# A change to a kernel

A Trainium2 kernel in raw Bass. Each change is traced through the code before it is run; then its result is given, and at the end why.

## The inputs

From the reference program:

~~~python
D_MODEL = 1024
BATCH = 1
SEQ = 512
DEPTH = 1
MIX_WIDTH = D_MODEL
ATTN_WIDTH = MIX_WIDTH // 2
POOL_WIDTH = MIX_WIDTH - ATTN_WIDTH
N_DIFF_HEADS = 4
DIFF_HEAD_DIM = ATTN_WIDTH // (2 * N_DIFF_HEADS)
DIFF_VALUE_DIM = 2 * DIFF_HEAD_DIM
ROT_DIM = DIFF_HEAD_DIM // 4
ROPE_THETA = 500000.0
Q_BLOCK = 128
POOL_WINDOWS = (2, 4, 8, 16)
N_POOL_GROUPS = len(POOL_WINDOWS)
POOL_GROUP_DIM = POOL_WIDTH // N_POOL_GROUPS
IN_COLS = 3 * ATTN_WIDTH + POOL_WIDTH
N_EXPERT_GROUPS = 4
EXPERTS_PER_GROUP = 8
N_EXPERTS = N_EXPERT_GROUPS * EXPERTS_PER_GROUP
TOP_K_IN_GROUP = 2
D_EXPERT = D_MODEL // 2
MOE_BLOCK = 128
RMS_EPS = 1e-6
N_MOD = 6
DEPTH_2 = 2
F32 = jnp.float32
GDN_HEADS = 6
GDN_DK = 64
GDN_DV = 64
GDN_CONV = 5
GDN_CHUNK = 64
GDN_QK_W = GDN_HEADS * GDN_DK
GDN_W = GDN_HEADS * GDN_DV
GDN_QKV_W = 2 * GDN_QK_W + GDN_W
MLA_HEADS = 6
MLA_NOPE = 64
MLA_ROPE = 32
MLA_V = 64
MLA_Q_RANK = 192
MLA_KV_RANK = 128
MLA_QBLOCK = 128
ROPE_THETA_2 = 10000.0
RWKV_HEADS = 4
def setup_inputs(seed=0):
    out = dict(first_inputs(seed))
    for name, value in second_inputs(seed + 1).items():
        if name != "x":
            out[name + "_2"] = value
    return out
def setup_inputs(seed=0):
    import zlib
    import numpy as np
    out = dict(_drawn_inputs(seed))
    spreads = {}
    factors = {'norm1_g': 8.0,
     'lambda_q1': 64.0,
     'lambda_k1': 7.563,
     'lambda_q2': 5.569,
     'lambda_k2': 8.0,
     'subln_g': 8.0,
     'pool_scale': 3.464,
     'norm2_g': 7.787,
     'b_router_group': 8.0,
     'b_router_expert': 8.0,
     'gdn_norm_g_2': 6.115,
     'mla_q_norm_g_2': 8.0,
     'mla_kv_norm_g_2': 8.0,
     'rwkv_w2_2': 3.186,
     'rwkv_a0_2': 3.741,
     'rwkv_k_k_2': 6.19,
     'rwkv_k_a_2': 5.74,
     'rwkv_ln_g_2': 6.559,
     'rwkv_ln_b_2': 7.101,
     'final_norm_g_2': 8.146}
    for name, (base, spread) in spreads.items():
        noise = np.random.default_rng([zlib.crc32(name.encode()), seed]).standard_normal(out[name].shape)
        drawn = base * np.exp(spread * noise) if base else spread * noise
        out[name] = jnp.asarray(drawn.astype(out[name].dtype))
    for name, factor in factors.items():
        out[name] = (out[name] * factor).astype(out[name].dtype)
    return out
~~~

## The kernel

This version passes the check below. Parts that the changes do not touch are left out, as marked.

~~~python
from contextlib import ExitStack
import numpy as np
import concourse.bass as bass
# ... lines 4 to 9 stand in the diff
P = 128
T = 512
D = 1024
KD = D // P
TT = T // P
UNIT = 4096
SLOTS = 6
EPS = 1e-6
# ... lines 18 to 23 stand in the diff
def _cols(table, spec):
    at = 0
# ... lines 26 to 31 left out
R1 = {}
# ... lines 33 to 39 stand in the diff
QK_M = NOPE + ROPE
CHUNK = P
# ... lines 42 to 52 left out
def take(eng, sem, value=1):
    eng.wait_ge(sem, value)
    eng.sem_clear(sem)
class Chain:
    def __init__(self, eng, sem):
        self.eng, self.sem, self.n = eng, sem, 0
    def __call__(self, ins):
        self.n += 1
        ins.then_inc(self.sem, 1)
        self.eng.wait_ge(self.sem, self.n)
    def mark(self, ins):
        self.n += 1
        ins.then_inc(self.sem, 1)
    def wait(self):
        self.eng.wait_ge(self.sem, self.n)
    def reset(self):
        if self.n:
            self.eng.wait_ge(self.sem, self.n)
            self.eng.sem_clear(self.sem)
        self.n = 0
def build(nc, xT_d, par1, row1, cn, invcnt, w_ada, w_in, w_pool, w_out, w_rg, w_re, w_gate, w_up, w_down,
          w2, out, debug=None):
    ctx = ExitStack()
    with ctx:
        def sb(name, shape, dt=F32):
            return ctx.enter_context(nc.sbuf_tensor(name, shape, dt))
        sems = {}
        def sem(name):
# ... lines 81 to 92 stand in the diff
        arena = sb("arena", [P, ARENA])
        ring = arena[:, 0:SLOTS * UNIT].rearrange("p (s n) -> p s n", s=SLOTS)
        c_sb = sb("c_sb", [P, N_CN])
        p1 = sb("p1", [P, N_P1])
        r1 = sb("r1", [P, N_R1])
        mod = sb("mod", [P, 48])
        small = sb("small", [P, 512])
        work = arena[:, SLOTS * UNIT:SLOTS * UNIT + 13000]
        bank = [ctx.enter_context(nc.psum_tensor(f"bank{i}", [P, 512], F32)) for i in range(8)]
        for_act = [sem(f"for_act{i}") for i in range(8)]
        for_dve = [sem(f"for_dve{i}") for i in range(8)]
        bank_free = [sem(f"bank_free{i}") for i in range(8)]
        slot_full = [sem(f"slot_full{i}") for i in range(SLOTS)]
        slot_free = [sem(f"slot_free{i}") for i in range(SLOTS)]
        def const(name, rows=P):
            a, b = CN[name]
            return c_sb[0:rows, a:b]
# ... lines 110 to 112 left out
        ident, ones, blk = const("ident"), const("ones"), const("blk")
# ... lines 114 to 134 left out
        ar.at = att0
# ... lines 136 to 141 left out
        rs = sb("rs", [P, T])
# ... lines 143 to 148 left out
        rw = Area(att0)
        lg, ohg, m_g = rw(TT, 36), rw(TT, 4), rw(TT, 1)
        rt_t, rt_i, rt_big = rw(TT, 8), rw(TT, 1), rw(4, 8)
# ... lines 152 to 164 stand in the diff
            return w_in[0, :, n * 512:(n + 1) * 512].rearrange("(k p) n -> p k n", p=P)
# ... lines 166 to 171 left out
        def slot(n, k=8):
            return ring[:, n % SLOTS, :].rearrange("p (k n) -> p k n", k=k)
# ... lines 174 to 182 left out
        def const2(name, rows=P):
# ... lines 184 to 245 left out
        m_wuq, m_wukv = la(2, 576), la(768)
        m_gate = la(2, T)
        def sp_second(sp):
# ... lines 249 to 255 stand in the diff
                    src, c, w = (w_in2, *UNITS2[n]) if n < 8 else (w_out2, 512 * (n - 8), 512)
                    src = src[bass.ds(l, 1), :, c:c + w].rearrange("a (k p) n -> p (a k) n", p=P)
                    sp.dma_start(slot2(n), src).then_inc(slot_full[n % 2], 16)
                take(sp, sem("par_free"))
                sp.dma_start(p2, w2["par"][bass.ds(l, 1)].rearrange("a p n -> p (a n)")).then_inc(sem("par_full"), 16)
                sp.dma_start(row2, w2["row"][bass.ds(l, 1), :].to_broadcast([P, 24])).then_inc(sem("par_full"), 16)
                for n in range(5):
                    unit(n)
# ... lines 264 to 276 stand in the diff
            sp.dma_start(out.rearrange("(k p) t -> p k t", p=P), hT[:]).then_inc(sem("out_stored"), 16)
            sp.wait_ge(sem("out_stored"), 16)
        def pe_second(pe, sumsq):
# ... lines 280 to 349 left out
            with pe.Fori(0, LAYERS) as l:
                sumsq(1, KD, 0)
                for i in range(9):
                    n, b = i // 3, i % 2
# ... lines 354 to 360 stand in the diff
                for t in range(TT):
                    for k in range(KD):
                        m = pe.matmul(bank[2][:, t * 24:(t + 1) * 24], hT[:, k, ts(t)], slot2(2)[:, k, 384:408],
# ... lines 364 to 380 left out
                for d in range(2):
                    for ht in range(3):
# ... lines 383 to 395 left out
                        for s in range(2):
                            take(pe, sem(f"R_full{s}"))
                            Y = g_TA[:, 4 + s, :]
# ... lines 399 to 402 left out
                        for s in range(2):
                            Y = g_TA[:, 4 + s, :]
# ... lines 405 to 419 left out
                    norm_over_heads()
# ... lines 421 to 427 stand in the diff
                        for b, lo in ((0, 0), (1, 64)):
# ... lines 429 to 433 left out
                    for ct in range(2):
# ... lines 435 to 461 left out
                        for s in range(2):
                            h = 2 * ct + s
                            Y = r_TA[:, 4 + s, :]
# ... lines 465 to 477 left out
                    take(pe, sem("y_full"))
# ... lines 479 to 484 left out
                for b, c, w, rows in ((0, 0, 128, 0), (1, 128, 64, 0), (2, 192, 128, 0), (3, 320, 32, 64)):
                    take(pe, bank_free[b])
                    column(b, 5, c, w, rows).then_inc(for_act[b], 1)
                sumsq(4, 2, 0, rows=[P, 64])
                sumsq(5, 1, 0)
                take(pe, sem("raw_full"))
# ... lines 491 to 497 stand in the diff
                    take(pe, bank_free[b])
                    pe.matmul(bank[b][0:QK_M, :], m_wuq[:, 0, h * QK_M:(h + 1) * QK_M], m_cq[:, 0, :], start=True, stop=False)
# ... lines 500 to 537 left out
                for i in range(8):
                    n, b = 6 + i // 4, i % 2
                    if i % 4 == 0:
# ... lines 541 to 547 stand in the diff
                        take(pe, slot_full[n % 2], 16)
# ... lines 549 to 554 left out
        def act_second(act, chain):
# ... lines 556 to 587 left out
            with act.Fori(0, LAYERS) as l:
# ... lines 589 to 674 left out
                        take(act, sem("ta_free"))
# ... lines 676 to 749 left out
                for i in range(8):
                    take(act, sem(f"sg_free{i % 2}"))
                    move(i % 2, m_gate[:, i % 2, :], bank[i % 2][:, :], ACT.Silu)
                    act.sem_inc(sem(f"sg_full{i % 2}"), 1)
                    if i % 4 == 3:
                        act.sem_inc(slot_free[(6 + i // 4) % 2], 1)
                chain.reset()
            take(act, sem("norm_in_full"))
            for i in range(KD):
# ... lines 759 to 765 stand in the diff
                pool.sem_inc(sem("pool_here"), 1)
# ... lines 767 to 792 left out
        def dve_second(dve, chain):
# ... lines 794 to 833 left out
            def recurrence(d, n_heads, u0, U, S, next_state, first_tile, add):
                nt = n_heads // 2
                for n in range(TT):
# ... lines 837 to 853 left out
                    src = bank[1][:, 0:nt * P].rearrange("p (h n) -> p h n", h=nt)
                    if add:
                        chain(dve.tensor_tensor(dst, dst, src, ALU.add))
                    else:
# ... lines 858 to 865 stand in the diff
            chain(dve.tensor_scalar(ang, ang, const2("invf")[R96], None, ALU.mult))
# ... lines 867 to 881 left out
            with dve.Fori(0, LAYERS) as l:
                take(dve, sem("par_full"), 32)
# ... lines 884 to 890 stand in the diff
# ... lines 891 to 998 left out
                        chain(dve.tensor_tensor_scan(L, const2("reset"), SG, 0.0, ALU.mult, ALU.add))
# ... lines 1000 to 1019 left out
                            dve.sem_inc(sem("ta_free"), 1)
# ... lines 1021 to 1054 left out
                        dve.sem_inc(sem("ta_free"), 1)
                dve.sem_inc(sem("ta_free"), 1)
                for i in range(2):
                    y = mix[:, 6 + i, :]
                    dve.sem_inc(sem("y_full"), 1)
# ... lines 1060 to 1108 left out
                for i in range(8):
# ... lines 1110 to 1116 stand in the diff
                    chain(dve.tensor_tensor(xT[:, m_, :], xT[:, m_, :], bank[b][:, :], ALU.add))
                    dve.sem_inc(bank_free[b], 1)
                    if m_ % 4 == 3:
                        dve.sem_inc(slot_free[(8 + m_ // 4) % 2], 1)
                dve.sem_inc(sem("par_free"), 1)
# ... lines 1122 to 1127 left out
        block = ctx.enter_context(nc.Block())
        @block.sync
        def _(sp):
            for n, u in enumerate(units):
                take(sp, slot_free[n % SLOTS])
# ... lines 1133 to 1151 stand in the diff
            for b in range(8):
                pool.sem_inc(bank_free[b], 1)
            for s in range(SLOTS):
                pool.sem_inc(slot_free[s], 1)
# ... lines 1156 to 1164 stand in the diff
                pool.sem_inc(sem(f"wT_free{j}"), 1)
            pool.memset(u_pad, 0.0).then_inc(sem("pad_zero"), 1)
# ... lines 1167 to 1172 stand in the diff
            def sumsq(b, tiles, n0, mat=ones, rows=None):
# ... lines 1174 to 1183 left out
            def modulation(first, n_units, b, ring_at):
                take(pe, bank_free[b])
                for n in range(n_units):
                    s = (ring_at + n) % SLOTS
                    take(pe, slot_full[s], 16)
                    for m in range(4):
                        col = (n * 4 + m)
                        for k in range(KD):
                            mm = pe.matmul(bank[b][:, col:col + 1], slot(s)[:, k, m * P:(m + 1) * P],
# ... lines 1193 to 1291 left out
                pe.wait_ge(sem("pooled"), g + 1)
# ... lines 1293 to 1295 left out
            for n in range(2):
                s = (16 + n) % SLOTS
                take(pe, slot_full[s], 16)
                for m in range(4):
                    b = 4 + m
                    take(pe, bank_free[b])
                    for k in range(KD):
                        mm = pe.matmul(bank[b][:, :], slot(s)[:, k, m * P:(m + 1) * P], mixT[:, k, :],
                                       start=(k == 0), stop=(k == KD - 1))
                    mm.then_inc(for_dve[b], 1)
                pe.wait_ge(sem("x_mixed"), 4 * n + 4)
                pe.sem_inc(slot_free[s], 1)
# ... lines 1308 to 1311 left out
            for t in range(TT):
                for k in range(KD):
# ... lines 1314 to 1350 stand in the diff
        def _(act):
            chain = Chain(act, sem("act_chain"))
            act.dma_start(p1[:], par1).then_inc(sem("params_loaded"), 16)
            act.dma_start(c_sb[:], cn).then_inc(sem("params_loaded"), 16)
            act.dma_start(r1[:], row1.to_broadcast([P, N_R1])).then_inc(sem("params_loaded"), 16)
# ... lines 1356 to 1454 left out
            for k in range(KD):
                act.wait_ge(sem("scaled"), KD + k + 1)
# ... lines 1457 to 1479 stand in the diff
        @block.vector
        def _(dve):
            chain = Chain(dve, sem("dve_chain"))
# ... lines 1483 to 1486 left out
            dve.tensor_reduce(small[:, 16:18], lam_p, AX.X, ALU.add).then_inc(sem("args_full"), 1)
# ... lines 1488 to 1563 left out
                dve.tensor_copy(u_pad[:, g, 0:T], pool_a[:, into, 0:T]).then_inc(sem("pooled"), 1)
                dve.wait_ge(sem("pooled"), g + 1)
# ... lines 1566 to 1576 left out
            iota = const("iota").rearrange("p (a b) -> p a b", a=1)
# ... lines 1578 to 1593 left out
            first_max(e_in2, 8, oh2, m_2)
            chain(dve.tensor_tensor(rt_arg.rearrange("p (t n) -> p t n", t=TT)[:, :, 0:4], gl, m_g.to_broadcast([P, TT, 4]), ALU.subtract))
# ... lines 1596 to 1643 stand in the diff
                chain(dve.scalar_tensor_tensor(xT[:, k, :], xT[:, k, :], par("final_g", k), rs[:], ALU.mult, ALU.mult))
            dve_second(dve, chain)
def constants():
    c = np.zeros((P, N_CN), np.float32)
    def put(name, a):
        c[:a.shape[0], CN[name][0]:CN[name][0] + a.shape[1]] = a
# ... lines 1650 to 1659 left out
    for o in (0, 64):
        cos[o:o + half] = np.cos(ang).T; cos[o + half:o + rot] = np.cos(ang).T
        sin[o:o + half] = np.sin(ang).T; sin[o + half:o + rot] = np.sin(ang).T
        for i in range(half):
# ... lines 1664 to 1670 stand in the diff
    ic = np.stack([1.0 / (np.clip(pos + w - 1 - w // 2 + 1, 0, T) - np.clip(pos - w // 2, 0, T)) for w in POOL_W])
    return c, ic.astype(np.float32)
def constants2():
    c = np.zeros((P, N_C2), np.float32)
    def put(name, a):
        c[:a.shape[0], C2[name][0]:C2[name][0] + a.shape[1]] = a
# ... lines 1677 to 1686 left out
    put("reset", np.tile((np.arange(T) % CHUNK != 0).astype(np.float32), (P, 1)))
# ... lines 1688 to 1704 left out
    par, row = [], []
# ... lines 1706 to 1726 left out
    def put(name, a):
        a = np.ascontiguousarray(a)
        arrays[name] = a
        return nc.dram_tensor(name, a.shape, mybir.dt.from_np(a.dtype), kind="ExternalInput").ap()
# ... lines 1731 to 1744 left out
~~~

## The check

Each version is built for the chip and then run in the instruction-level simulator with its race detector on. The run must end, and the outputs must be finite and agree with the reference within bounds. A version can fail by a data race, a semaphore race, a deadlock, NaN or inf, wrong values, a read of memory that it has not written, or a refusal by the build. The simulator fills memory that was never written with NaN and refuses most reads of bytes that still belong to an earlier tile.

## Change 1, to the kernel above

~~~diff
--- before.py
+++ after.py
@@ -4,6 +4,7 @@
 from concourse import mybir
 F32 = mybir.dt.float32
 I32 = mybir.dt.int32
+U32 = mybir.dt.uint32
 ALU = mybir.AluOpType
 ACT = mybir.ActivationFunctionType
 AX = mybir.AxisListType
@@ -18,6 +19,9 @@
 DEBUG = []
 HEADS, HD = 4, 64
 E_GROUPS, E_PER, N_EXP, FE = 4, 8, 32, 512
+N_MORE = 7
+N_BLK = N_EXP + N_MORE
+NO_SLOT = 1 << 20
 POOL_W = (2, 4, 8, 16)
 POOL_PAD = 8
 P1 = {}
@@ -33,7 +37,7 @@
 N_R1 = _cols(R1, [("lambda", 256), ("b_router", 36)])
 CN = {}
 N_CN = _cols(CN, [("ident", 128), ("ones", 128), ("blk", 128), ("rotA", 128), ("cosA", 512), ("sinA", 512),
-                  ("iota", 8), ("scal", 8)])
+                  ("iota", 32), ("scal", 8), ("lt", 128), ("tok", 12)])
 LAYERS = 2
 GH, MH, RH, GD = 6, 6, 4, 64
 NOPE, ROPE = 64, 32
@@ -81,12 +85,16 @@
             if name not in sems:
                 sems[name] = ctx.enter_context(nc.semaphore(name))
             return sems[name]
-        for late, early in (("xy_full0", "hid_full0"), ("xy_full1", "hid_full1"), ("v_full0", "hid_full2"),
-                            ("v_full1", "hid_full3"), ("t_full0", "comb_full0"), ("t_full1", "comb_full1"),
+        for late, early in (("xy_full0", "hid_full0"), ("xy_full1", "hid_full1"), ("v_full0", "hidT_full0"),
+                            ("v_full1", "hidT_full1"), ("pad_free0", "wgt_free0"), ("pad_free1", "wgt_free1"),
+                            ("pad_full0", "xt_full0"), ("pad_full1", "xt_full1"), ("R_full0", "y_full0"),
+                            ("R_full1", "y_full1"),
                             ("d_args0", "max_full01"), ("d_args1", "max_full11"), ("d_full0", "slot_full2"),
                             ("d_full1", "slot_full3"), ("cb_full0", "slot_full4"), ("cb_full1", "slot_full5")):
             sems[late] = sem(early)
-        comb_d = nc.dram_tensor("comb_scratch", (N_EXP, T), F32).ap()
+        h_d = nc.dram_tensor("h_scratch", (T, D), F32).ap()
+        y_d = nc.dram_tensor("y_scratch", (2 * T, D), F32).ap()
+        slot_d = nc.dram_tensor("slot_scratch", (N_BLK * P, 4), I32).ap()
         xT = sb("xT", [P, KD, T])
         hT = sb("hT", [P, KD, T])
         ARENA = 39300
@@ -152,13 +160,28 @@
         e_in, e_in2, oh1, oh2, m_1, m_2 = rw(TT, 8), rw(TT, 8), rw(TT, 8), rw(TT, 8), rw(TT, 1), rw(TT, 1)
         rt_arg, rt_exp = rw(TT * 5), rw(TT * 5)
         rt_s = rw(3, TT, 1)
-        comb_tok = rw(TT, N_EXP)
-        comb_row = rs
         am = Area()
-        yacc = am(KD, T)
-        hid = [am(4, T) for _ in range(2)]
-        comb_bc = [am(1, T) for _ in range(2)]
-        sg = am(2, T)
+        h_tok = am(4, D)
+        am.at = 0
+        X = [am(D) for _ in range(2)]
+        XT = [am(KD, P) for _ in range(2)]
+        sg = am(2, 512)
+        hid = am(2, 512)
+        hidT = am(2, 512)
+        Yb = [am(D) for _ in range(2)]
+        assert am.at <= 11000
+        am.at = 11000
+        info = am(N_BLK, 4).bitcast(I32)
+        cur = [am(4).bitcast(I32) for _ in range(2)]
+        rows = am(2, TT, 4).bitcast(I32)
+        dest = am(2, TT).bitcast(U32)
+        meta = am(8).bitcast(I32)
+        M1, M2, Ms = am(TT, N_EXP), am(TT, N_EXP), am(TT, N_EXP)
+        posn, prod = am(TT, N_EXP), am(TT, N_EXP)
+        cnt, nblk, ends, base = am(N_EXP), am(N_EXP), am(N_EXP), am(N_EXP)
+        dst_f, more_f = am(2, TT), am(8)
+        more_t = am(N_MORE, N_EXP)
+        y_tok = arena[:, 0:2 * TT * D].rearrange("p (t k d) -> p t k d", t=TT, k=2)
         def ada_unit(n):
             return w_ada[0, :, n * 512:(n + 1) * 512].rearrange("(k p) n -> p k n", p=P)
         def in_unit(n):
@@ -249,7 +272,7 @@
             take(sp, sem("go_sp"))
             sp.dma_start(c2, w2["cn"]).then_inc(sem("const2_full"), 16)
             pos = w2["positions"].to_broadcast([P, T])
-            sp.dma_start(hT[:, 7, :].bitcast(I32), pos).then_inc(sem("pos_full"), 16)
+            sp.dma_start(hT[:, 7, :].bitcast(I32), pos).then_inc(sem("const2_full"), 16)
             with sp.Fori(0, LAYERS) as l:
                 def unit(n):
                     take(sp, slot_free[n % 2])
@@ -264,13 +287,13 @@
                 take(sp, sem("go_sp"))
                 for lo, name in ((0, "rwkv_w2"), (64, "rwkv_a2")):
                     sp.dma_start(r_w[lo:lo + 64], w2[name][bass.ds(l, 1)].rearrange("a e k n -> k (a e) n"))\
-                      .then_inc(sem("lora_full"), 16)
+                      .then_inc(sem("small_w_full"), 16)
                 unit(5)
                 take(sp, sem("go_sp"))
                 uq = w2["mla_w_uq"][bass.ds(l, 1)]
-                sp.dma_start(m_wuq[:, 0, :], uq[:, 0:P, :].rearrange("a k n -> k (a n)")).then_inc(sem("latent_full"), 16)
-                sp.dma_start(m_wuq[0:64, 1, :], uq[:, P:192, :].rearrange("a k n -> k (a n)")).then_inc(sem("latent_full"), 16)
-                sp.dma_start(m_wukv, w2["mla_w_ukv"][bass.ds(l, 1)].rearrange("a k n -> k (a n)")).then_inc(sem("latent_full"), 16)
+                sp.dma_start(m_wuq[:, 0, :], uq[:, 0:P, :].rearrange("a k n -> k (a n)")).then_inc(sem("small_w_full"), 16)
+                sp.dma_start(m_wuq[0:64, 1, :], uq[:, P:192, :].rearrange("a k n -> k (a n)")).then_inc(sem("small_w_full"), 16)
+                sp.dma_start(m_wukv, w2["mla_w_ukv"][bass.ds(l, 1)].rearrange("a k n -> k (a n)")).then_inc(sem("small_w_full"), 16)
                 for n in range(6, 10):
                     unit(n)
             sp.wait_ge(sem("done"), 1)
@@ -354,7 +377,7 @@
                     if i % 3 == 0:
                         take(pe, slot_full[n % 2], 16)
                     if i == 0:
-                        take(pe, sem("h2_full"), KD)
+                        take(pe, sem("tiles_full"), KD)
                     take(pe, bank_free[b])
                     column(b, n, (i % 3) * P, P).then_inc(for_act[b], 1)
                 take(pe, bank_free[2])
@@ -421,7 +444,7 @@
                 for i in range(2):
                     take(pe, sem("v_ch_full"))
                     to_tokens(4 + i, r_f[:, 4 + i, :])
-                take(pe, sem("lora_full"), 32)
+                take(pe, sem("small_w_full"), 32)
                 take(pe, sem("wa_full"))
                 for e in range(2):
                     for ct in range(2):
@@ -491,7 +514,7 @@
                 take(pe, bank_free[3])
                 pe.matmul(bank[3][64:96, :], const2("rotM")[64:96, 64:96], m_kr[64:96, 0, :], start=True, stop=True)\
                   .then_inc(for_dve[3], 1)
-                take(pe, sem("latent_full"), 48)
+                take(pe, sem("small_w_full"), 48)
                 take(pe, sem("latent_in_full"), 2)
                 for h in range(MH):
                     b = h % 2
@@ -541,7 +564,7 @@
                         take(pe, slot_full[n % 2], 16)
                     take(pe, bank_free[b])
                     column(b, n, (i % 4) * P, P).then_inc(for_act[b], 1)
-                take(pe, sem("gated_full"), KD)
+                take(pe, sem("tiles_full"), KD)
                 for m_ in range(8):
                     n, b = 8 + m_ // 4, 4 + m_ % 4
                     if m_ % 4 == 0:
@@ -759,7 +782,7 @@
                 square(xT[:, i, :], i % 2)
             root(1, 1.0 / D, last=1)
         def pool_second(pool):
-            for name in ("par_free", "pad_free0", "pad_free1", "R_free0", "R_free1", "ta_free"):
+            for name in ("par_free", "R_free0", "R_free1", "ta_free"):
                 pool.sem_inc(sem(name), 1)
             chain = Chain(pool, sem("pool_chain"))
             def meet():
@@ -858,8 +881,7 @@
                         chain(dve.tensor_copy(dst, src))
                     dve.sem_inc(bank_free[1], 1)
             meet()
-            dve.wait_ge(sem("const2_full"), 16)
-            dve.wait_ge(sem("pos_full"), 16)
+            dve.wait_ge(sem("const2_full"), 32)
             R96 = slice(0, QK_M)
             ang, turns = hT[R96, 0, :], hT[R96, 1, :]
             chain(dve.tensor_copy(ang, hT[R96, 7, :].bitcast(I32)))
@@ -884,7 +906,7 @@
                 take(dve, sem("rs_full"))
                 for k in range(KD):
                     dve.scalar_tensor_tensor(hT[:, k, :], xT[:, k, :], par2("norm_g", k), rs[:], ALU.mult,
-                                             ALU.mult).then_inc(sem("h2_full"), 1)
+                                             ALU.mult).then_inc(sem("tiles_full"), 1)
                 for i in range(2):
                     chain(dve.memset(pads[i][:, 0:2], 0.0))
                     chain(dve.memset(pads[i][:, 2 + T:4 + T], 0.0))
@@ -1110,7 +1132,7 @@
                     take(dve, sem(f"sg_full{i % 2}"))
                     chain(dve.tensor_tensor(mix[:, i, :], mix[:, i, :], m_gate[:, i % 2, :], ALU.mult))
                     dve.sem_inc(sem(f"sg_free{i % 2}"), 1)
-                    dve.sem_inc(sem("gated_full"), 1)
+                    dve.sem_inc(sem("tiles_full"), 1)
                 for m_ in range(8):
                     b = 4 + m_ % 4
                     take(dve, for_dve[b])
@@ -1133,19 +1155,25 @@
                 sp.dma_start(slot(n), u).then_inc(slot_full[n % SLOTS], 16)
                 if n == 0:
                     sp.dma_start(xT[:], xT_d.rearrange("(k p) t -> p k t", p=P)).then_inc(sem("x_loaded"), 16)
+            def expert_weights(e_j, e, ring_at):
+                for i, (w, k) in enumerate(((w_gate, 8), (w_up, 8), (w_down, 4))):
+                    take(sp, slot_free[ring_at + i])
+                    src = w[0].rearrange("(i j) d n -> i j d n", j=1 if e_j is None else 2)
+                    src = src[bass.ds(e, 1), 0 if e_j is None else e_j].rearrange("a (k p) n -> p (a k) n", p=P)
+                    sp.dma_start(slot(ring_at + i, k), src).then_inc(slot_full[ring_at + i], 16)
             with sp.Fori(0, N_EXP // 2) as pair:
                 for j in range(2):
-                    for i, (w, k) in enumerate(((w_gate, 8), (w_up, 8), (w_down, 4))):
-                        s = 3 * j + i
-                        take(sp, slot_free[s])
-                        src = w[0].rearrange("(i j) d n -> i j d n", j=2)[bass.ds(pair, 1), j].rearrange(
-                            "a (k p) n -> p (a k) n", p=P)
-                        sp.dma_start(slot(s, k), src).then_inc(slot_full[s], 16)
-                    take(sp, sem(f"comb_free{j}"))
-                    if j == 0:
-                        sp.wait_ge(sem("comb_stored"), 16)
-                    row = comb_d.rearrange("(i j) t -> i j t", j=2)[bass.ds(pair, 1), j, :]
-                    sp.dma_start(comb_bc[j][:, 0, :], row.to_broadcast([P, T])).then_inc(sem(f"comb_full{j}"), 16)
+                    expert_weights(j, pair, 3 * j)
+            sp.wait_ge(sem("routed"), 2)
+            n_more = sp.value_load(meta[0:1, 7:8], min_val=0, max_val=N_MORE)
+            with sp.Fori(0, N_MORE) as m:
+                with sp.If(m < n_more):
+                    expert = sp.value_load(meta[0:1, bass.ds(m, 1)], min_val=0, max_val=N_EXP - 1)
+                    expert_weights(None, expert, 0)
+            sp.wait_ge(sem("y_stored"), 1)
+            for t in range(TT):
+                sp.dma_start(y_tok[:, t], y_d[2 * t * P:2 * (t + 1) * P, :].rearrange("(p k) d -> p k d", k=2))\
+                  .then_inc(sem("y_loaded"), 16)
             sp_second(sp)
         @block.gpsimd
         def _(pool):
@@ -1156,9 +1184,8 @@
             for name in ("rs_free",):
                 pool.sem_inc(sem(name), 1)
             for j in range(2):
-                pool.sem_inc(sem(f"comb_free{j}"), 1)
                 pool.sem_inc(sem(f"sg_free{j}"), 1)
-                pool.sem_inc(sem(f"hid_free{j}"), 1)
+                pool.sem_inc(sem(f"x_free{j}"), 2)
                 pool.sem_inc(sem(f"sq_free{j}"), 1)
                 pool.sem_inc(sem(f"probs_free{j}"), 1)
                 pool.sem_inc(sem(f"wgt_free{j}"), 1)
@@ -1167,6 +1194,59 @@
             pool.wait_ge(sem("scores_done"), 1)
             for g in range(4):
                 pool.dma_start(inv_c[:, g, :], invcnt[g:g + 1, :].to_broadcast([P, T])).then_inc(sem("inv_loaded"), 16)
+            pchain = Chain(pool, sem("pool_chain"))
+            pool.wait_ge(sem("pooled"), 1)
+            pchain(pool.memset(info, NO_SLOT))
+            pool.dma_start(slot_d.rearrange("(s b) c -> s b c", s=P), info).then_inc(sem("slot_table"), 16)
+            pool.wait_ge(sem("slot_table"), 16)
+            pool.wait_ge(sem("routed"), 1)
+            for k in range(2):
+                for t in range(TT):
+                    pool.indirect_dma_start(
+                        slot_d, bass.IndirectOffsetOnAxis(ap=dest[:, k, t:t + 1], axis=0), rows[:, k, t, :], None,
+                        bounds_check=N_BLK * P - 1, oob_is_err=False).then_inc(sem("slot_table"), 16)
+            pool.wait_ge(sem("slot_table"), 16 + 16 * 2 * TT)
+            pool.dma_start(info, slot_d.rearrange("(b s) c -> s b c", s=P)).then_inc(sem("slot_table"), 16)
+            pool.wait_ge(sem("slot_table"), 32 + 16 * 2 * TT)
+            pool.wait_ge(sem("h_stored"), 16 * TT)
+            for j in range(2):
+                pchain(pool.memset(X[j], 0.0))
+            def gather(j, block, first=False):
+                if not first:
+                    take(pool, sem(f"ys_done{j}"), 16)
+                pool.sem_inc(sem(f"yb_free{j}"), 1)
+                take(pool, sem(f"x_free{j}"), 2)
+                pchain(pool.tensor_copy(cur[j], info[:, block, :].rearrange("p a c -> p (a c)") if not isinstance(block, int)
+                                        else info[:, block, :]))
+                pool.indirect_dma_start(
+                    X[j], None, h_d, bass.IndirectOffsetOnAxis(ap=cur[j][:, 0:1].bitcast(U32), axis=0),
+                    bounds_check=T - 1, oob_is_err=False).then_inc(sem(f"x_full{j}"), 16)
+            def scatter(j):
+                take(pool, sem(f"y_full{j}"))
+                pool.indirect_dma_start(
+                    y_d, bass.IndirectOffsetOnAxis(ap=cur[j][:, 1:2].bitcast(U32), axis=0), Yb[j], None,
+                    bounds_check=2 * T - 1, oob_is_err=False).then_inc(sem(f"ys_done{j}"), 16)
+            gather(0, 0, first=True)
+            gather(1, 1, first=True)
+            scatter(0)
+            pchain.reset()
+            with pool.Fori(0, N_EXP // 2 - 1) as pair:
+                for j in range(2):
+                    gather(j, bass.ds(2 * pair + 2 + j, 1))
+                    scatter(1 - j)
+                pchain.reset()
+            scatter(1)
+            pool.wait_ge(sem("routed"), 2)
+            n_more = pool.value_load(meta[0:1, 7:8], min_val=0, max_val=N_MORE)
+            pchain.reset()
+            with pool.Fori(0, N_MORE) as m:
+                with pool.If(m < n_more):
+                    gather(0, bass.ds(m + N_EXP, 1))
+                    scatter(0)
+                    pchain.reset()
+            for j in range(2):
+                pool.wait_ge(sem(f"ys_done{j}"), 16)
+            pool.sem_inc(sem("y_stored"), 1)
             pool_second(pool)
         @block.tensor
         def _(pe):
@@ -1314,37 +1394,77 @@
                     mm = pe.matmul(bank[0][:, t * 36:(t + 1) * 36], hT[:, k, t * P:(t + 1) * P], w_router[:, k, :],
                                    start=(k == 0), stop=(k == KD - 1))
             mm.then_inc(for_dve[0], 1)
-            pe.wait_ge(sem("comb_ready"), 1)
-            take(pe, bank_free[1])
             for t in range(TT):
-                mm = pe.transpose(bank[1][0:N_EXP, t * P:(t + 1) * P], comb_tok[:, t, :], ident)
-            mm.then_inc(for_act[1], 1)
-            with pe.Fori(0, N_EXP // 2) as pair:
+                for c in range(2):
+                    b = 1 + c
+                    take(pe, bank_free[b])
+                    for k in range(4):
+                        mm = pe.transpose(bank[b][:, k * P:(k + 1) * P], hT[:, 4 * c + k, t * P:(t + 1) * P], ident)
+                    mm.then_inc(for_act[b], 1)
+            pe.wait_ge(sem("choices_full"), 1)
+            take(pe, bank_free[0])
+            for t in range(TT):
+                for i in range(t):
+                    pe.matmul(bank[0][:, t * N_EXP:(t + 1) * N_EXP], ones, Ms[:, i, :], start=(i == 0), stop=False)
+                pe.matmul(bank[0][:, t * N_EXP:(t + 1) * N_EXP], const("lt"), Ms[:, t, :], start=(t == 0), stop=True)
+            for t in range(TT):
+                mm = pe.matmul(bank[0][:, TT * N_EXP:(TT + 1) * N_EXP], ones, Ms[:, t, :], start=(t == 0), stop=(t == TT - 1))
+            mm.then_inc(for_dve[0], 1)
+            def turn_inputs(j):
+                take(pe, sem(f"x_full{j}"), 16)
+                for c, reader in ((0, for_act), (1, for_dve)):
+                    take(pe, bank_free[c])
+                    for k in range(4):
+                        mm = pe.transpose(bank[c][:, k * P:(k + 1) * P], X[j][:, (4 * c + k) * P:(4 * c + k + 1) * P], ident)
+                    mm.then_inc(reader[c], 1)
+            def gate_up(j, ring_at):
+                take(pe, sem(f"xt_full{j}"), 2)
+                for i, reader in ((0, for_act), (1, for_dve)):
+                    take(pe, slot_full[ring_at + i], 16)
+                    take(pe, bank_free[2 + i])
+                    for k in range(KD):
+                        mm = pe.matmul(bank[2 + i][:, :], XT[j][:, k, :], slot(ring_at + i)[:, k, :], start=(k == 0),
+                                       stop=(k == KD - 1))
+                    mm.then_inc(reader[2 + i], 1)
+            def down(j, ring_at):
+                take(pe, sem(f"hid_full{j}"))
+                take(pe, bank_free[4])
+                for f in range(4):
+                    mm = pe.transpose(bank[4][:, f * P:(f + 1) * P], hid[:, j, f * P:(f + 1) * P], ident)
+                mm.then_inc(for_act[4], 1)
+                take(pe, slot_full[ring_at + 2], 16)
+                take(pe, sem(f"hidT_full{j}"))
+                for c in range(2):
+                    take(pe, bank_free[5 + c])
+                    for f in range(4):
+                        mm = pe.matmul(bank[5 + c][:, :], hidT[:, j, f * P:(f + 1) * P],
+                                       slot(ring_at + 2, 4)[:, f, c * 512:(c + 1) * 512], start=(f == 0), stop=(f == 3))
+                    mm.then_inc(for_act[5 + c], 1)
+            turn_inputs(0)
+            with pe.Fori(0, N_EXP // 2 - 1) as pair:
                 for j in range(2):
-                    g_s, u_s, d_s = 3 * j, 3 * j + 1, 3 * j + 2
-                    take(pe, slot_full[g_s], 16)
-                    take(pe, slot_full[u_s], 16)
-                    for f in range(4):
-                        for w, s in ((0, g_s), (1, u_s)):
-                            b = 2 * w + f % 2
-                            take(pe, bank_free[b])
-                            for k in range(KD):
-                                mm = pe.matmul(bank[b][:, :], slot(s)[:, k, f * P:(f + 1) * P], hT[:, k, :],
-                                               start=(k == 0), stop=(k == KD - 1))
-                            mm.then_inc((for_act, for_dve)[w][b], 1)
-                    take(pe, slot_full[d_s], 16)
-                    for m in range(KD):
-                        b = 4 + m % 4
-                        take(pe, bank_free[b])
-                        for f in range(4):
-                            if m == 0:
-                                take(pe, sem(f"hid_full{f}"))
-                                if f == 3:
-                                    pe.sem_inc(slot_free[g_s], 1)
-                                    pe.sem_inc(slot_free[u_s], 1)
-                            mm = pe.matmul(bank[b][:, :], slot(d_s, 4)[:, f, m * P:(m + 1) * P], hid[j][:, f, :],
-                                           start=(f == 0), stop=(f == 3))
-                        mm.then_inc(for_dve[b], 1)
+                    gate_up(j, 3 * j)
+                    turn_inputs(1 - j)
+                    down(j, 3 * j)
+            gate_up(0, 0)
+            turn_inputs(1)
+            down(0, 0)
+            gate_up(1, 3)
+            down(1, 3)
+            pe.wait_ge(sem("routed"), 2)
+            n_more = pe.value_load(meta[0:1, 7:8], min_val=0, max_val=N_MORE)
+            with pe.Fori(0, N_MORE) as m:
+                with pe.If(m < n_more):
+                    turn_inputs(0)
+                    gate_up(0, 0)
+                    down(0, 0)
+            pe.wait_ge(sem("y_summed"), TT)
+            for d in range(KD):
+                b = d % 4
+                take(pe, bank_free[b])
+                for t in range(TT):
+                    mm = pe.transpose(bank[b][:, t * P:(t + 1) * P], y_tok[:, t, 0, d * P:(d + 1) * P], ident)
+                mm.then_inc(for_dve[b], 1)
             sumsq(1, KD, 0)
             pe_second(pe, sumsq)
         @block.scalar
@@ -1457,23 +1577,62 @@
                 act.activation(hT[:, k, :], hT[:, k, :], ACT.Identity, bias=mod[:, 24 + k:25 + k]).then_inc(sem("h_ready"), 1)
             take(act, sem("args_full"))
             act.activation(rt_exp, rt_arg, ACT.Exp).then_inc(sem("func_full"), 1)
-            take(act, for_act[1])
-            chain(act.activation(comb_row[0:N_EXP, :], bank[1][0:N_EXP, :], ACT.Copy))
-            act.sem_inc(bank_free[1], 1)
-            act.dma_start(comb_d, comb_row[0:N_EXP, :]).then_inc(sem("comb_stored"), 16)
+            for t in range(TT):
+                for c in range(2):
+                    b = 1 + c
+                    take(act, for_act[b])
+                    chain(act.activation(h_tok[:, t, c * 512:(c + 1) * 512], bank[b][:, :], ACT.Copy))
+                    act.sem_inc(bank_free[b], 1)
+                act.dma_start(h_d[t * P:(t + 1) * P, :], h_tok[:, t, :]).then_inc(sem("h_stored"), 16)
+            act.wait_ge(sem("h_stored"), 16 * TT)
+            def turned(j):
+                take(act, for_act[0])
+                chain(act.activation(XT[j][:, 0:4, :].rearrange("p k n -> p (k n)"), bank[0][:, :], ACT.Copy))
+                act.sem_inc(bank_free[0], 1)
+                act.sem_inc(sem(f"xt_full{j}"), 1)
+                act.sem_inc(sem(f"x_free{j}"), 1)
+            def gated(j, ring_at):
+                take(act, for_act[2])
+                take(act, sem(f"sg_free{j}"))
+                chain(act.activation(sg[:, j, :], bank[2][:, :], ACT.Silu))
+                act.sem_inc(bank_free[2], 1)
+                act.sem_inc(slot_free[ring_at], 1)
+                act.sem_inc(sem(f"sg_full{j}"), 1)
+            def downed(j, ring_at):
+                take(act, for_act[4])
+                chain(act.activation(hidT[:, j, :], bank[4][:, :], ACT.Copy))
+                act.sem_inc(bank_free[4], 1)
+                act.sem_inc(sem(f"hidT_full{j}"), 1)
+                take(act, sem(f"yb_free{j}"))
+                for c in range(2):
+                    take(act, for_act[5 + c])
+                    chain(act.activation(Yb[j][:, c * 512:(c + 1) * 512], bank[5 + c][:, :], ACT.Copy))
+                    act.sem_inc(bank_free[5 + c], 1)
+                act.sem_inc(slot_free[ring_at + 2], 1)
+                act.sem_inc(sem(f"y_full{j}"), 1)
+            turned(0)
             chain.reset()
-            with act.Fori(0, N_EXP // 2) as pair:
+            with act.Fori(0, N_EXP // 2 - 1) as pair:
                 for j in range(2):
-                    for f in range(4):
-                        b = f % 2
-                        take(act, for_act[b])
-                        take(act, sem(f"sg_free{f % 2}"))
-                        chain(act.activation(sg[:, f % 2, :], bank[b][:, :], ACT.Silu))
-                        act.sem_inc(bank_free[b], 1)
-                        act.sem_inc(sem(f"sg_full{f % 2}"), 1)
+                    gated(j, 3 * j)
+                    turned(1 - j)
+                    downed(j, 3 * j)
                 chain.reset()
+            gated(0, 0)
+            turned(1)
+            downed(0, 0)
+            gated(1, 3)
+            downed(1, 3)
+            chain.reset()
+            act.wait_ge(sem("routed"), 2)
+            n_more = act.value_load(meta[0:1, 7:8], min_val=0, max_val=N_MORE)
+            with act.Fori(0, N_MORE) as m:
+                with act.If(m < n_more):
+                    turned(0)
+                    gated(0, 0)
+                    downed(0, 0)
+                    chain.reset()
             act.wait_ge(sem("x_moe"), 8)
-            act.wait_ge(sem("comb_stored"), 16)
             squares(lambda i: xT[:, i, :], KD)
             inverse_root(1, 1.0 / D)
             act_second(act, chain)
@@ -1596,48 +1755,94 @@
             dve.tensor_tensor(rt_arg.rearrange("p (t n) -> p t n", t=TT)[:, :, 4:5], m_2, m_1, ALU.subtract).then_inc(sem("args_full"), 1)
             take(dve, sem("func_full"))
             ex = rt_exp.rearrange("p (t n) -> p t n", t=TT)
-            den, w1, w2 = rt_s[:, 0], rt_s[:, 1], rt_s[:, 2]
+            den, w1, w2_ = rt_s[:, 0], rt_s[:, 1], rt_s[:, 2]
             chain(dve.tensor_reduce(den, ex[:, :, 0:4], AX.X, ALU.add))
             chain(dve.tensor_scalar(w1, ex[:, :, 4:5], 1.0, None, ALU.add))
             chain(dve.tensor_tensor(w1, w1, den, ALU.mult))
             chain(dve.reciprocal(w1, w1))
-            chain(dve.tensor_tensor(w2, w1, ex[:, :, 4:5], ALU.mult))
-            chain(dve.tensor_tensor(oh1, oh1, w1.to_broadcast([P, TT, 8]), ALU.mult))
-            chain(dve.tensor_tensor(oh2, oh2, w2.to_broadcast([P, TT, 8]), ALU.mult))
-            chain(dve.tensor_tensor(oh1, oh1, oh2, ALU.add))
-            for g in range(4):
-                chain(dve.tensor_tensor(comb_tok[:, :, 8 * g:8 * g + 8], oh1, ohg[:, :, g:g + 1].to_broadcast([P, TT, 8]), ALU.mult))
-            dve.sem_inc(sem("comb_ready"), 1)
-            chain(dve.memset(yacc, 0.0))
+            chain(dve.tensor_tensor(w2_, w1, ex[:, :, 4:5], ALU.mult))
+            for M, oh in ((M1, oh1), (M2, oh2)):
+                for g in range(4):
+                    chain(dve.tensor_tensor(M[:, :, 8 * g:8 * g + 8], oh, ohg[:, :, g:g + 1].to_broadcast([P, TT, 8]), ALU.mult))
+            chain(dve.tensor_tensor(Ms, M1, M2, ALU.add))
+            dve.sem_inc(sem("choices_full"), 1)
+            take(dve, for_dve[0])
+            chain(dve.tensor_copy(posn, bank[0][:, 0:TT * N_EXP].rearrange("p (t e) -> p t e", t=TT)))
+            chain(dve.tensor_copy(cnt, bank[0][:, TT * N_EXP:(TT + 1) * N_EXP]))
+            dve.sem_inc(bank_free[0], 1)
+            chain(dve.tensor_scalar(nblk, cnt, 128.0, None, ALU.is_gt))
+            for full in (256.0, 384.0):
+                chain(dve.scalar_tensor_tensor(nblk, cnt, full, nblk, ALU.is_gt, ALU.add))
+            chain(dve.tensor_tensor_scan(ends, ones[:, 0:N_EXP], nblk, 0.0, ALU.mult, ALU.add))
+            ex32 = const("iota")
+            chain(dve.tensor_tensor(base, ends, nblk, ALU.subtract))
+            chain(dve.tensor_tensor(base, base, ex32, ALU.subtract))
+            chain(dve.tensor_scalar(base, base, 128.0, float((N_EXP - 1) * P), ALU.mult, ALU.add))
+            over_t = lambda v: v.rearrange("p (o e) -> p o e", o=1).to_broadcast([P, TT, N_EXP])
+            chain(dve.scalar_tensor_tensor(prod, posn, 128.0, over_t(base), ALU.is_ge, ALU.mult))
+            chain(dve.tensor_tensor(prod, prod, posn, ALU.add))
+            chain(dve.scalar_tensor_tensor(posn, over_t(ex32), 128.0, prod, ALU.mult, ALU.add))
+            tok0 = CN["tok"][0]
+            for k, (M, w) in enumerate(((M1, w1), (M2, w2_))):
+                chain(dve.tensor_tensor(prod, M, posn, ALU.mult))
+                chain(dve.tensor_reduce(dst_f[:, k, :].rearrange("p (t o) -> p t o", o=1), prod, AX.X, ALU.add))
+                chain(dve.tensor_copy(rows[:, k, :, 0], c_sb[:, tok0:tok0 + TT]))
+                chain(dve.tensor_copy(rows[:, k, :, 1], c_sb[:, tok0 + (1 + k) * TT:tok0 + (2 + k) * TT]))
+                chain(dve.tensor_copy(rows[:, k, :, 2:3].bitcast(F32), w))
+                chain(dve.tensor_copy(rows[:, k, :, 3:4].bitcast(F32), w))
+            chain(dve.tensor_copy(dest.rearrange("p k t -> p (k t)"), dst_f.rearrange("p k t -> p (k t)")))
+            dve.sem_inc(sem("routed"), 1)
+            m_iota = const("iota")[:, 0:N_MORE].rearrange("p (m o) -> p m o", o=1).to_broadcast([P, N_MORE, N_EXP])
+            m_ends = ends.rearrange("p (o e) -> p o e", o=1).to_broadcast([P, N_MORE, N_EXP])
+            chain(dve.tensor_tensor(more_t, m_ends, m_iota, ALU.is_le))
+            chain(dve.tensor_reduce(more_f[:, 0:N_MORE].rearrange("p (m o) -> p m o", o=1), more_t, AX.X, ALU.add))
+            chain(dve.tensor_scalar(more_f[:, 0:N_MORE], more_f[:, 0:N_MORE], float(N_EXP - 1), None, ALU.min))
+            chain(dve.tensor_copy(more_f[:, 7:8], ends[:, N_EXP - 1:N_EXP]))
+            chain(dve.tensor_copy(meta, more_f))
+            dve.sem_inc(sem("routed"), 1)
+            dve.wait_ge(sem("h_stored"), 16 * TT)
+            def turned(j):
+                take(dve, for_dve[1])
+                chain(dve.tensor_copy(XT[j][:, 4:8, :].rearrange("p k n -> p (k n)"), bank[1][:, :]))
+                dve.sem_inc(bank_free[1], 1)
+                dve.sem_inc(sem(f"xt_full{j}"), 1)
+                dve.sem_inc(sem(f"x_free{j}"), 1)
+            def hidden(j, ring_at):
+                take(dve, sem(f"sg_full{j}"))
+                take(dve, for_dve[3])
+                chain(dve.scalar_tensor_tensor(hid[:, j, :], bank[3][:, :], cur[j][:, 2:3].bitcast(F32), sg[:, j, :],
+                                               ALU.mult, ALU.mult))
+                dve.sem_inc(bank_free[3], 1)
+                dve.sem_inc(slot_free[ring_at + 1], 1)
+                dve.sem_inc(sem(f"sg_free{j}"), 1)
+                dve.sem_inc(sem(f"hid_full{j}"), 1)
+            turned(0)
             chain.reset()
-            with dve.Fori(0, N_EXP // 2) as pair:
+            with dve.Fori(0, N_EXP // 2 - 1) as pair:
                 for j in range(2):
-                    take(dve, sem(f"hid_free{j}"))
-                    for f in range(4):
-                        take(dve, sem(f"sg_full{f % 2}"))
-                        if f == 0:
-                            take(dve, sem(f"comb_full{j}"), 16)
-                        chain(dve.tensor_tensor(sg[:, f % 2, :], sg[:, f % 2, :], comb_bc[j][:, 0, :], ALU.mult))
-                        if f == 3:
-                            dve.sem_inc(sem(f"comb_free{j}"), 1)
-                        b = 2 + f % 2
-                        take(dve, for_dve[b])
-                        chain(dve.tensor_tensor(hid[j][:, f, :], bank[b][:, :], sg[:, f % 2, :], ALU.mult))
-                        dve.sem_inc(bank_free[b], 1)
-                        dve.sem_inc(sem(f"sg_free{f % 2}"), 1)
-                        dve.sem_inc(sem(f"hid_full{f}"), 1)
-                    for m in range(KD):
-                        b = 4 + m % 4
-                        take(dve, for_dve[b])
-                        chain(dve.tensor_tensor(yacc[:, m, :], yacc[:, m, :], bank[b][:, :], ALU.add))
-                        if m == KD - 1:
-                            dve.sem_inc(slot_free[3 * j + 2], 1)
-                            dve.sem_inc(sem(f"hid_free{j}"), 1)
-                        dve.sem_inc(bank_free[b], 1)
+                    hidden(j, 3 * j)
+                    turned(1 - j)
                 chain.reset()
+            hidden(0, 0)
+            turned(1)
+            hidden(1, 3)
+            chain.reset()
+            n_more = dve.value_load(meta[0:1, 7:8], min_val=0, max_val=N_MORE)
+            with dve.Fori(0, N_MORE) as m:
+                with dve.If(m < n_more):
+                    turned(0)
+                    hidden(0, 0)
+                    chain.reset()
+            for t in range(TT):
+                if t == 0:
+                    dve.wait_ge(sem("y_loaded"), 16 * TT)
+                chain(dve.tensor_tensor(y_tok[:, t, 0, :], y_tok[:, t, 0, :], y_tok[:, t, 1, :], ALU.add))
+                dve.sem_inc(sem("y_summed"), 1)
             for m in range(8):
-                chain(dve.scalar_tensor_tensor(xT[:, m, :], yacc[:, m, :], mod[:, 40 + m:41 + m], xT[:, m, :],
+                take(dve, for_dve[m % 4])
+                chain(dve.scalar_tensor_tensor(xT[:, m, :], bank[m % 4][:, :], mod[:, 40 + m:41 + m], xT[:, m, :],
                                                ALU.mult, ALU.add))
+                dve.sem_inc(bank_free[m % 4], 1)
                 dve.sem_inc(sem("x_moe"), 1)
             dve.wait_ge(sem("rs_ready"), 7)
             for k in range(KD):
@@ -1664,7 +1869,10 @@
             R[o + half + i, o + i] = -1.0
             R[o + i, o + half + i] = 1.0
     put("cosA", cos); put("sinA", sin); put("rotA", R)
-    put("iota", np.tile(np.arange(8, dtype=np.float32), (P, 1)))
+    put("iota", np.tile(np.arange(32, dtype=np.float32), (P, 1)))
+    put("lt", (np.arange(P)[:, None] < np.arange(P)[None]).astype(np.float32))
+    tok = np.arange(P)[:, None] + P * np.arange(TT)[None]
+    put("tok", np.concatenate([tok, 2 * tok, 2 * tok + 1], axis=1).astype(np.float32))
     s = np.zeros((P, 8), np.float32); s[:, 0] = EPS
     put("scal", s)
     pos = np.arange(T)
~~~

### Trace

1. Diff in order.
- U32, N_MORE=7, N_BLK=39, NO_SLOT; `iota` widened to 32, `lt` and `tok` added to c_sb.
- Semaphore aliases: pad_free→wgt_free, pad_full→xt_full, R_full→y_full, v_full→hidT_full; DRAM `h_d`, `y_d`, `slot_d`.
- Arena views X, XT, sg, hid, hidT, Yb, the table at 11000, `y_tok` over the ring.
- Merged semaphores const2_full, small_w_full, tiles_full; pad_free left out of the pool_second seeding.
- SP: expert weights, extra blocks, y load. Pool: slot table, gather, scatter.
- PE: h transposes, ranks, block pipeline. ACT: copies, Silu. DVE: routing arithmetic, weighting, final sum.
- Constants written.

2. Space inside the arena. X takes 0..2048, XT to 4096, sg to 5120, hid to 6144, hidT to 7168, Yb to 9216, under the 11000 assert. The table: info 156, cur 8, rows 32, dest 8, meta 8, three masks 384, posn and prod 256, four vectors 128, dst_f and more_f 16, more_t 224, so 1220, ending at 12220, inside 13000. c_sb grows 164 columns, 656 bytes; the whole SBUF total cannot be formed.

3. Do h_tok (0..4096) and X/XT collide? ACT stores h_tok with `h_stored`; Pool, ACT and DVE each `wait_ge(sem("h_stored"), 16 * TT)`, the full 64, before writing X or XT. That also orders the gathers' read of `h_d`. The offset att0 of the routing scratch is not printed; the old `memset(yacc, 0.0)` at 0..4096 ran while PE could still read comb_tok, which at least places comb_tok outside h_tok. Its distance from 11000, and what attention or pooling kept there, stand in left-out lines.

4. Does the wider `iota` break first_max? It is called with 8 and group masks are width 4, so an 8-wide table already had to be cut for the groups; the cutting line is left out. The new `ex32` takes all 32 columns.

5. Ranks. `lt[s,p] = s < p` as lhsT gives the count of earlier tokens in the tile; `ones` with Ms[i], i<t, adds earlier tiles. Groups in bank 0 run one after another; a later start clears bits, not data, by the Trainium skill on PSUM, so finished columns survive. Counts go to columns 128..160. Both are read under for_dve[0] and freed.

6. Slots. For rank 5 of expert 3: 384+5=389. For rank 128 with `start` earlier extra blocks: base=(start−e)·128+3968, sum e·128+128+base = 4096+128·start, block 32+start. Rank 256 falls one block later. Can extras exceed 7? An expert with x extras needs at least 128x+1 tokens and the total is 1024, so eight are impossible. meta[m] counts ends ≤ m, the first expert whose range covers m; column 7 holds the total. Scan semantics, 1·state+nblk, give the inclusive sum.

7. Slot table. info is filled with 1<<20, stored to all 4992 rows, waited at 16; eight indirect stores are waited at 16+128=144; the reload is waited at 160. Each wait demands the full sum, so the shared-semaphore caution of the Trainium skill's DMA page does not bite. The eight stores name distinct rows, and every dest is below 4992. Reads of rows and dest follow `routed` 1, after chained copies.

8. Padding rows. Token index 1<<20 exceeds 511, so X keeps its old data; X was memset to 0.0 first, hence no NaN. The weight bits 0x00100000 form a tiny finite float. The output index exceeds 1023 and is skipped. Each token writes rows 2·tok and 2·tok+1 once, so all 1024 y rows exist before the load.

9. Pipeline, first trips. Pool: gather block 0, gather 1, scatter(0). PE: turn 0, gate 0, turn 1, down 0; ACT raises y_full0; Pool scatters, takes ys_done0, gathers block 2, then scatters block 1. PE meanwhile wants turn 0 (block 2) between gate 1 and down 1; gather 2 is issued ahead of scatter(1), so no cycle. Middle trips repeat this. Last pair=14: gathers 30 and 31, scatter of 30 inside, scatter of 31 after. PE tail: gate 0, turn 1, down 0, gate 1, down 1. Counts: turned(0) 1+15=16, gate_up(0) 15+1=16; turned(1) and gate_up(1) 16 each; y_full likewise 16 each.

10. Is any buffer overwritten early? XT[j] is rewritten only after a transpose issued behind gate_up(j); matmuls complete in program order by the Trainium skill on TensorE. hid[j] waits for_dve[3], behind the earlier down(j). hidT[j] waits for_act[4]. Yb[j] waits yb_free, given after ys_done. cur[j] is rewritten after ys_done, which follows hidden(j). sg has its free pair. x_free needs both ACT and DVE: seeded 2, taken 2.

11. Extra blocks. All five engines read meta[7] after `routed` 2, DVE after its own chained copy, so they branch alike. Slots 0..2 are freed once per use; each If body resets its chains. With n_more=0, ys_done0 and ys_done1 each still hold 16 and the final waits pass; with n_more=7 each gather takes the previous one's.

12. y_tok covers ring slots 0 and 1. SP loads after `y_stored`, which follows every scatter and hence every down. DVE waits 64, sums, PE waits y_summed=4, transposes into banks 0..3 twice under bank_free, and DVE reads one PSUM input with a per-partition scalar: legal.

13. Merged semaphores. tiles_full gets 8, is cleared by PE, then gets 8 after PE has produced the gates. small_w_full gets 32, then 48 behind a second go_sp; who raises that is left out. const2_full 32 is the exact sum of two DMAs. pad_free inherits the wgt_free seed of 1 provided attention returns it, which is not printed. Semaphores rise by about four names, a total that cannot be formed.

14. Operands. Pool touches no PSUM; hidden has one PSUM tensor input; narrow PSUM writes do not occur; matmul outputs are 512 columns at most. The two final scatters, blocks 30 and 31, may overlap in time but on different rows.

15. Every printed count balances and no fault emerges. The riskiest new access is the gather into X[j] with skipped rows, closed by `pchain(pool.memset(X[j], 0.0))` and by `take(pool, sem(f"x_free{j}"), 2)`. Residual doubt lies in unseen overlaps near offset 11000 and in the reused semaphores. A pass is forecast.

Verdict before the run: it passes the check (chance of passing: 71 in 100).

### Result

The version failed with a semaphore race.

~~~text
SemaphoreRace: Pool (I-15632) drains, which waits for semaphore $178  to reach 256, the software DGE's count for the DMAs it queued on it, but the semaphore is at 0 after being decremented or cleared by PE (I-2036) without a dma_reset: on hardware Pool is still waiting (dma_reset the semaphore before clearing it).
~~~

## Trying a fix

The message says that Pool, draining, expects semaphore $178 to reach 256, the software DGE's count, while PE has cleared it to 0. 256 is sixteen DMAs of 16, and step 9 counts sixteen gathers per `j`; the semaphore is therefore one of `x_full0` and `x_full1`. Change 1's gathers raise it with `.then_inc(sem(f"x_full{j}"), 16)`, and `take(pe, sem(f"x_full{j}"), 16)` clears it every time. The same slip stands in `take(pool, sem(f"ys_done{j}"), 16)`, on which the scatters count. A repair has to leave every Pool DMA semaphore uncleared, with growing waits. The gathers can count on `slot_table`, which stands at 160 and is never cleared; Pool waits there and hands PE a plain `x_full` increment. Python loops on Pool make each count a constant, and no semaphore is added.

~~~diff
--- before.py
+++ after.py
@@ -1212,7 +1212,8 @@
             for j in range(2):
                 pchain(pool.memset(X[j], 0.0))
-            def gather(j, block, first=False):
-                if not first:
-                    take(pool, sem(f"ys_done{j}"), 16)
+            loaded, stored = [0], [0, 0]
+            def gather(j, block):
+                if stored[j]:
+                    pool.wait_ge(sem(f"ys_done{j}"), 16 * stored[j])
                 pool.sem_inc(sem(f"yb_free{j}"), 1)
                 take(pool, sem(f"x_free{j}"), 2)
@@ -1221,5 +1222,8 @@
                 pool.indirect_dma_start(
                     X[j], None, h_d, bass.IndirectOffsetOnAxis(ap=cur[j][:, 0:1].bitcast(U32), axis=0),
-                    bounds_check=T - 1, oob_is_err=False).then_inc(sem(f"x_full{j}"), 16)
+                    bounds_check=T - 1, oob_is_err=False).then_inc(sem("slot_table"), 16)
+                loaded[0] += 1
+                pool.wait_ge(sem("slot_table"), 32 + 16 * 2 * TT + 16 * loaded[0])
+                pool.sem_inc(sem(f"x_full{j}"), 1)
             def scatter(j):
                 take(pool, sem(f"y_full{j}"))
@@ -1227,11 +1231,12 @@
                     y_d, bass.IndirectOffsetOnAxis(ap=cur[j][:, 1:2].bitcast(U32), axis=0), Yb[j], None,
                     bounds_check=2 * T - 1, oob_is_err=False).then_inc(sem(f"ys_done{j}"), 16)
-            gather(0, 0, first=True)
-            gather(1, 1, first=True)
+                stored[j] += 1
+            gather(0, 0)
+            gather(1, 1)
             scatter(0)
             pchain.reset()
-            with pool.Fori(0, N_EXP // 2 - 1) as pair:
+            for pair in range(N_EXP // 2 - 1):
                 for j in range(2):
-                    gather(j, bass.ds(2 * pair + 2 + j, 1))
+                    gather(j, 2 * pair + 2 + j)
                     scatter(1 - j)
                 pchain.reset()
@@ -1240,11 +1245,12 @@
             n_more = pool.value_load(meta[0:1, 7:8], min_val=0, max_val=N_MORE)
             pchain.reset()
-            with pool.Fori(0, N_MORE) as m:
-                with pool.If(m < n_more):
-                    gather(0, bass.ds(m + N_EXP, 1))
+            for m in range(N_MORE):
+                with pool.If(n_more > m):
+                    gather(0, m + N_EXP)
                     scatter(0)
+                    pool.wait_ge(sem("ys_done0"), 16 * stored[0])
                     pchain.reset()
             for j in range(2):
-                pool.wait_ge(sem(f"ys_done{j}"), 16)
+                pool.wait_ge(sem(f"ys_done{j}"), 16 * (N_EXP // 2))
             pool.sem_inc(sem("y_stored"), 1)
             pool_second(pool)
@@ -1412,5 +1418,5 @@
             mm.then_inc(for_dve[0], 1)
             def turn_inputs(j):
-                take(pe, sem(f"x_full{j}"), 16)
+                take(pe, sem(f"x_full{j}"))
                 for c, reader in ((0, for_act), (1, for_dve)):
                     take(pe, bank_free[c])
~~~

No printed line then clears a semaphore that a Pool DMA raises. Gathers are awaited one by one, up to 160 + 16 · 39 = 784; each scatter buffer is awaited before reuse, and an extra block awaits its own scatter inside its `If`. PE still receives sixteen handoffs per buffer. Risks are the comparison `n_more > m` with a plain number, large wait values, and faults in left-out lines, such as reused semaphores or arena overlaps, that the first stop hid. Chance of passing: 66 in 100.

The patched version passed the check.

The run confirms that the uncleared counts and the plain handoff pass together; no hunk ran alone, and the patched version was not run on a chip. The patch cures the fault, giving up Pool's hardware loops and the overlap of each gather with the Pool DMA issued after it. "A repair has to leave every Pool DMA semaphore uncleared" is too strict: the message also allows a `dma_reset` first. "sixteen handoffs per buffer" leaves out extra blocks: buffer 0 gets up to 23.

## Why change 1 failed

The rule comes from the message: a semaphore that Pool's software DGE counts must not be cleared or decremented without a `dma_reset`, because a Pool drain waits for the cumulative count. Before the change the printed expert loads were SP's DMAs, for which `take` passed, and the printed Pool DMAs raised `inv_loaded`, which no printed line clears. By the message a chip would hang in the drain (not run).

The trace in hindsight. Step 9 balanced the counts of `turned` and `gate_up` and looked for cycles, but never asked whether PE may clear a semaphore fed by Pool's DMAs. Step 10 checked `x_free`; `x_full` was never traced by name. The assumption was that `take`, sound for SP's `slot_full` DMAs, is equally sound for a software DMA. In the same change `slot_table`, also fed by Pool, is only awaited at rising totals (16, 144, 160) and never cleared.

Step 11 accepted the `ys_done` takes in the same way; the message reports only PE's clear, so their fault follows from the rule and not from a run. The patched version awaits those semaphores at rising totals too. Step 15's "Every printed count balances" was true of the values seen by the waits, and left out the DGE's own running count; its "no fault emerges" was false. Step 7's arithmetic stands, and the patched version counts its gathers on from that 160.

To carry over. When a change adds DMAs issued from Pool, list each semaphore they increment and check that no engine clears or decrements it without a `dma_reset`. Awaiting rising totals, as `slot_table` does, meets that rule.
